# A change to a kernel

A Trainium2 kernel in Tile. Each change is traced through the code before it is run; then its result is given, and at the end why.

## The inputs

From the reference program:

~~~python
D_MODEL = 2048
BATCH = 1
SEQ = 256
DEPTH = 1
D_MIX = D_MODEL
HEAD_DIM = 64
NSA_HEADS = 16
NSA_KV_GROUPS = 2
NSA_REP = NSA_HEADS // NSA_KV_GROUPS
NSA_WIDTH = NSA_HEADS * HEAD_DIM
KV_WIDTH = NSA_KV_GROUPS * HEAD_DIM
CMP_BLOCK = 32
CMP_STRIDE = 16
CMP_HIDDEN = 256
SEL_BLOCK = 64
SEL_TOPK = 16
WINDOW = 512
Q_BLOCK = 128
FORCED_SCORE = 1.0e4
SSM_WIDTH = D_MIX - NSA_WIDTH
SSM_HEADDIM = 64
SSM_HEADS = SSM_WIDTH // SSM_HEADDIM
SSM_GROUPS = 4
SSM_REP = SSM_HEADS // SSM_GROUPS
SSM_STATE = 128
CONV_WIDTH = 4
CHUNK = 256
XBC_WIDTH = SSM_WIDTH + 2 * SSM_GROUPS * SSM_STATE
ROPE_THETA = 500000.0
ROT_DIM = HEAD_DIM // 4
N_EXPERT_GROUPS = 4
EXPERTS_PER_GROUP = 8
N_EXPERTS = N_EXPERT_GROUPS * EXPERTS_PER_GROUP
EXPERT_TOPK = 2
D_EXPERT = 512
MOE_BLOCK = 128
DEEPNORM_ALPHA = (2 * DEPTH) ** 0.25
DEEPNORM_BETA = (8 * DEPTH) ** -0.25
NORM_EPS = 1e-5
PROJ_WIDTHS = (NSA_WIDTH, 6 * KV_WIDTH, 3 * NSA_HEADS, SSM_WIDTH, XBC_WIDTH, SSM_HEADS)
~~~

## The kernel

This version passes the check below. Parts that the changes do not touch are left out, as marked.

~~~python
import math
from contextlib import ExitStack
import numpy as np
import concourse.bass as bass
import concourse.tile as tile
from concourse import mybir
from concourse._compat import with_exitstack
F32 = mybir.dt.float32
F32R = mybir.dt.float32r
BF16 = mybir.dt.bfloat16
I32 = mybir.dt.int32
AF = mybir.ActivationFunctionType
OP = mybir.AluOpType
X = mybir.AxisListType.X
PSUM = bass.MemoryType.PSUM
P = 128
T = 256
D = 2048
KT = D // P
NEG = -1.0e30
ALPHA = 2.0 ** 0.25
EPS = 1e-5
TINY = float(np.finfo(np.float32).tiny)
INV_FREQ = (np.float32(500000.0) ** (-np.arange(0, 16, 2, dtype=np.float32) / np.float32(16))).astype(np.float32)
# ... lines 25 to 27 left out
MAGIC = 12582912.0
NE = 32
CAP = 64
FE = 512
NBLK = 7
RAW = ("A", "B")
SPLIT = ("C", "D", "E")
XT_HI, XT_LO = (10, 11), "ACC"
QS, DXU = "F", "F"
KS = 16
YN, QHL = "G", ("G", 20)
XBC = (19, 20)
XTOK = (19, 20)
EARLY, CMP = 16, 19
CW1 = ("F", "G")
KHL = 20
ZS = 16
YS_HI, YS_LO = 10, 11
HP = (10, 11)
RT = 19
XGS = 19
RING = ((20, 16), "F", "H", "I", "G", "A", "B", "E", "C", "D", "ACC")
WORK = 23
CHUNKS = ["a", "kv", "q0", "q1", "x0", "x1", "x2", "x3", "z0", "z1"]
COLUMNS = [("conv_w", 64), ("conv_b", 16), ("ssm_norm_w", 8), ("cmp_k_b1", 2), ("cmp_v_b1", 2),
           ("cmp_k_pe", 16), ("cmp_v_pe", 16), ("ln1_g", 16), ("ln1_b", 16)]
def bcast_rows(ap, n=P):
    return bass.AP(tensor=ap.tensor, offset=ap.offset, ap=[[0, n]] + [list(d) for d in ap.ap])
@with_exitstack
def block_kernel(ctx: ExitStack, tc: tile.TileContext, I: dict, out: bass.AP):
    nc = tc.nc
    pe, dve, act, pool = nc.tensor, nc.vector, nc.scalar, nc.gpsimd
    consts = ctx.enter_context(tc.tile_pool(name="consts", bufs=1))
    big = ctx.enter_context(tc.tile_pool(name="big", bufs=1))
    ps = ctx.enter_context(tc.tile_pool(name="ps", bufs=1, space=PSUM))
    ctx.enter_context(tc.manual_schedule())
    BANKS = {"acc": 3, "s": 2, "t": 2, "o": 1}
    def bank(tag, name, dt=F32):
        return ps.tile([P, 512], dt, name=name, tag=tag, bufs=BANKS[tag])
    extra = {}
    def slot(i, name, dt=F32):
        if isinstance(i, str):
            return (extra[0] if i in "HI" else big).tile([P, 4096], dt, name=name, tag=f"d{i}")
        return (extra[0] if i > 20 else big).tile([P, 2048], dt, name=name, tag=f"s{i}")
    def halves(t):
        return [t[:, :2048], t[:, 2048:]]
    def f(ap):
        return ap.bitcast(F32)
    x_raw = [slot(XTOK[h], f"xraw{h}") for h in range(2)]
    def load_x(c):
        nc.sync.dma_start(x_raw[c // 2][:, 1024 * (c % 2):1024 * (c % 2) + 1024], I["x_t"][c])
    early = slot(EARLY, "early")
    ident = consts.tile([P, P], F32, name="ident")
    dve.memset(ident, 1.0)
    pool.affine_select(ident, ident, pattern=[[1, P]], compare_op=OP.is_equal, fill=0.0, base=0,
                       channel_multiplier=-1)
    fctx = ExitStack()
    fr = fctx.enter_context(tc.tile_pool(name="front", bufs=1))
    wk = fctx.enter_context(tc.tile_pool(name="fwork", bufs=2))
    pos_i = fr.tile([P, 2], I32, name="pos_i")
    nc.scalar.dma_start(pos_i, I["positions"][0].rearrange("(a p) -> p a", p=P))
    posc_i = fr.tile([16, 1], I32, name="posc_i")
# ... lines 90 to 92 left out
    heads = fr.tile([P, 48], F32, name="heads")
    dtb, nega, dsk = [heads[:, 16 * j:16 * j + 16] for j in range(3)]
    columns = fr.tile([P, 284], F32, name="columns")
    pcol, cw2v = columns[:, :156], columns[:, 156:].rearrange("p (k c) -> p k c", k=2)
    off, at = {}, 0
# ... lines 98 to 100 left out
    def load_small():
        nc.scalar.dma_start(heads, bcast_rows(I["heads"]))
        nc.scalar.dma_start(columns, I["columns"])
    def load_small2():
        nc.sync.dma_start(ln1.rearrange("p j k -> p (j k)"), I["ln1_pk"])
    identb = fr.tile([P, P], BF16, name="identb")
    identr = fr.tile([P, P], F32R, name="identr")
    maskb = fr.tile([P, P], BF16, name="maskb")
# ... lines 109 to 116 left out
    tri = fr.tile([P, T], F32, name="tri")
# ... lines 118 to 120 left out
    cm01 = fr.tile([P, 2, 16], F32, name="cm01")
# ... lines 122 to 124 left out
    blockm = fr.tile([P, 8], F32, name="blockm")
# ... lines 126 to 142 left out
    ones = consts.tile([P, P], F32, name="ones")
    dve.memset(ones, 1.0)
    onesb = consts.tile([P, P], BF16, name="onesb")
    dve.memset(onesb, 1.0)
    strictb = consts.tile([P, P], BF16, name="strictb")
# ... lines 148 to 150 left out
    epsc = consts.tile([P, 1], F32, name="epsc")
    dve.memset(epsc, EPS)
    slots = consts.tile([P, P], F32, name="slots")
    pool.iota(slots, pattern=[[1, P]], base=1, channel_multiplier=0, allow_small_or_imprecise_dtypes=True)
    desc = consts.tile([P, NE], F32, name="desc")
    pool.iota(desc, pattern=[[-1, NE]], base=NE, channel_multiplier=0, allow_small_or_imprecise_dtypes=True)
    bi = consts.tile([P, 8], F32, name="bi")
    pool.iota(bi, pattern=[[1, 8]], base=0, channel_multiplier=0, allow_small_or_imprecise_dtypes=True)
    ln1 = consts.tile([P, 2, KT], F32, name="ln1")
    dve.tensor_copy(identb, ident)
    dve.tensor_copy(identr, ident)
    cmneg = fr.tile([P, 2, 16], F32, name="cmneg")
    dve.tensor_scalar(cmneg, cm01, -1.0, -NEG, op0=OP.add, op1=OP.mult)
    ohr = fr.tile([64, 16], F32R, name="ohr")
# ... lines 165 to 167 left out
    NP = len(pieces)
    raws, splits = {}, {}
    def load(i):
        if i >= NP:
            return
        n, w, k4 = pieces[i]
        if i % 2 == 0:
            raws["t"] = halves(slot(RAW[i // 2 % 2], f"raw{i}"))
        t = raws["t"][i % 2][:, :4 * w]
        nc.sync.dma_start(t, I["w_a"][i] if n == "a" else I["w_dense"][i - 4])
        raws[i] = t.rearrange("p (k c) -> p k c", k=4)
    def split(i, half=None):
        if i >= NP:
            return
# ... lines 182 to 184 left out
        hi, lo = splits[i]
# ... lines 186 to 197 left out
    def split_x(c):
        raw = x_raw[c // 2].rearrange("p (k t) -> p k t", t=T)
        for j in range(2):
            k = slice(4 * (c % 2) + 2 * j, 4 * (c % 2) + 2 * j + 2)
            hi = xh[c // 2][:, k]
            act.copy(hi, raw[:, k])
            dve.tensor_tensor(xl[c // 2][:, k], raw[:, k], f(hi), op=OP.subtract)
    cw1, cw1t = [], {}
    def load_cw1(j):
        kv, h = j // 2, j % 2
        if h == 0:
            cw1.append([])
            cw1t[0] = halves(slot(CW1[kv], "cw1"))
        t = cw1t[0][h]
        nc.sync.dma_start(t, I["cmp_w1"][j])
        cw1[kv].append(t.rearrange("p (k c) -> p k c", c=256))
    cs = fr.tile([P, 2, 2, 8], F32, name="cs")
    csc = fr.tile([16, 1, 2, 8], F32, name="csc")
    def rope_table(tab, pos, n, cols, name):
        pf = fr.tile([n, cols, 1], F32, name=name + "_pf")
        dve.tensor_copy(pf[:, :, 0], pos)
        ang = wk.tile([n, cols, 2, 8], F32, name=name + "_ang", tag="qrt")
        for j in range(8):
            dve.tensor_scalar(ang[:, :, :, j], pf.to_broadcast([n, cols, 2]), float(INV_FREQ[j]), None, op0=OP.mult)
        k = wk.tile([n, cols, 2, 8], F32, name=name + "_k", tag="qrs")
# ... lines 223 to 233 left out
    def rope(dst, src, cos, sin, tmp):
        x1, x2 = src[..., 0:8], src[..., 8:16]
        dve.tensor_mul(tmp[..., 0:8], x2, sin)
        dve.tensor_mul(tmp[..., 8:16], x1, sin)
        dve.tensor_mul(dst[..., 0:8], x1, cos)
        dve.tensor_mul(dst[..., 8:16], x2, cos)
        dve.tensor_sub(dst[..., 0:8], dst[..., 0:8], tmp[..., 0:8])
        dve.tensor_add(dst[..., 8:16], dst[..., 8:16], tmp[..., 8:16])
    pacc = {}
    yh, yl = {}, {}
    def xk(tl, kt):
        return tl[kt // 8][:, kt % 8]
    def mm(i):
        n, w, k4 = pieces[i]
        hi, lo = splits.pop(i)
# ... lines 249 to 290 left out
    def half_done(i, n, last):
        split(i + 2, 1)
        if last and i < NP - 1:
            evac(n, 0, pacc[n][0])
        for fn, args in mid.get(i, []):
            fn(*args)
    cmp_ = {}
    gates = fr.tile([P, 2, 16, 3], F32, name="gates")
    dt = fr.tile([P, 2, 16], F32, name="dt")
    v_sb = fr.tile([P, 2, 2, P], F32, name="v_sb")
# ... lines 301 to 303 left out
    acc = {}
    stats = consts.tile([P, 2, 8, 6], F32, name="stats")
    def conv(q4, b, p):
        cw0, cb0 = off["conv_w"], off["conv_b"]
        col = lambda r, ct: pcol[:, r + ct:r + ct + 1]
        cts = [4 * q4 + 2 * b + j for j in range(2)]
        src = [p[:, j * T:(j + 1) * T] for j in range(2)]
        dst = [xbc[q4 // 2][:, ct % 8] for ct in cts]
        for j in range(2):
            act.activation(dst[j], src[j], AF.Identity, scale=col(cw0 + 48, cts[j]), bias=col(cb0, cts[j]))
        for s in (1, 2, 3):
            for j in range(2):
                dve.scalar_tensor_tensor(dst[j][:, s:], src[j][:, :T - s], col(cw0 + 16 * (3 - s), cts[j]),
                                         dst[j][:, s:], op0=OP.mult, op1=OP.add)
    def evac_q(n, a, pq):
        p = pq.rearrange("p (h d) -> p h d", d=64)
        if a == 0:
            qhl[n] = slot(QHL[int(n[1])], "qhl", F32R)[:, :2048].rearrange("p (a h u d) -> p a h u d", a=2, h=8, u=2)
        qr = wk.tile([P, 8, 64], F32, name="qr", tag="w2")
        act.activation(qr, p, AF.Copy, scale=0.125)
        tmp = wk.tile([P, 8, 16], F32, name="qrt")
        src = wk.tile([P, 8, 16], F32, name="qrs")
        dve.tensor_scalar(src, p[:, :, 0:16], 0.125, None, op0=OP.mult)
        rope(qr, src, cs[:, a, 0:1, :].to_broadcast([P, 8, 8]), cs[:, a, 1:2, :].to_broadcast([P, 8, 8]), tmp)
        qrs[n, a] = qr
    def split_q(n, a):
        qr, qh = qrs.pop((n, a)), qhl[n][:, a]
        act.copy(qh[:, :, 0], qr)
        dve.tensor_tensor(qh[:, :, 1], qr, f(qh[:, :, 0]), op=OP.subtract)
    def evac(n, a, pb):
# ... lines 334 to 340 left out
        elif n == "kv":
# ... lines 342 to 345 left out
            kr = wk.tile([P, 2, 2, 64], F32, name="kr", tag="w2")
            act.copy(kr, pk)
            dve.tensor_copy(v_sb[:, a], p[:, :, 1, :])
            tmp = wk.tile([P, 2, 2, 16], F32, name="krt", tag="qrt")
# ... lines 350 to 368 left out
        else:
# ... lines 370 to 373 left out
            else:
                dve.tensor_add(acc[a][:, s], acc[a][:, s], pb)
                for h in range(2):
                    dve.bn_stats(stats[:, a, 2 * c + h], acc[a][:, 512 * c + 256 * h:512 * c + 256 * h + 256])
    def final_sums(cut, a, p):
        h = cut.start // 256
        v = acc[a][:, 1536 + cut.start:1536 + cut.stop]
        dve.tensor_add(v, v, p)
        if h == 1 and a == 0:
            for b in range(2):
                sums_t(3, b, (0, 1))
        dve.bn_stats(stats[:, a, 6 + h], v)
    dta = fr.tile([P, 2, 16], F32, name="dta")
    nacs = fr.tile([P, 2, 16], F32, name="nacs")
    acr = fr.tile([64, T], F32R, name="acr")
    def gates_dt():
        gf = gates.rearrange("p a h c -> p (a h c)")
        act.activation(gf, gf, AF.Exp, scale=-1.0)
        dve.tensor_scalar(gf, gf, 1.0, None, op0=OP.add)
        dve.reciprocal(gf, gf)
        dneg = fr.tile([P, 2, 16], F32, name="dneg")
# ... lines 395 to 404 left out
    def decay_sums():
# ... lines 406 to 414 left out
        zero = wk.tile([64, T], F32, name="zero", tag="w1")
# ... lines 416 to 420 left out
    kcr = fr.tile([P, 2, 2, 16], F32R, name="kcr")
# ... lines 422 to 439 left out
    def cmp_hidden():
        ph = bank("t", "p_hid")[:, :256]
        for i in range(8):
            for kv in range(2):
                for j in range(2):
                    q = 32 * (2 * kv + j)
                    pe.matmul(ph[q:q + 32], kb[kv][:, 2 * i + j].rearrange("p g c -> p (g c)"),
                              cw1[kv][i // 4][:, (2 * i + j) % 8], start=(i == 0), stop=(i == 7),
                              skip_group_check=True)
        hs = wk.tile([P, 256], F32, name="hs", tag="w1")
        act.copy(hs, ph)
        cmp_[1] = hs
    def cmp_gelu():
# ... lines 453 to 457 left out
        for kv in range(2):
            b0 = off["cmp_k_b1" if kv == 0 else "cmp_v_b1"]
            ht = fr.tile([P, 2, 2, 16], F32, name=f"hidT{kv}")
# ... lines 461 to 465 left out
    def cmp_keys():
# ... lines 467 to 473 left out
        tmpc = fr.tile([16, 2, 16], F32, name="kct")
# ... lines 475 to 478 left out
    def cmp_keys_t():
        kc2 = cmp_[2]
        pkt = bank("t", "p_kct")[:, :32].rearrange("p (g c) -> p g c", g=2)
        for g in range(2):
            pe.transpose(pkt[:, g], kc2[:, g].rearrange("p u d -> p (u d)"), ident[:16, :16])
        dve.tensor_copy(kcr[:, :, 0], pkt)
        dve.tensor_tensor(kcr[:, :, 1], pkt, f(kcr[:, :, 0]), op=OP.subtract)
    vcb, pcT = {}, {}
    def cmp_values_rep(g):
        vcb["rep"] = wk.tile([P, 2, 8, 16], F32, name="rep", tag="w1")
        dve.tensor_copy(vcb["rep"], hidT[1][:, :, g, None, :].to_broadcast([P, 2, 8, 16]))
    def cmp_values(g):
        rep = vcb.pop("rep")
        vcb[g] = fr.tile([P, 8, 64], F32, name=f"vcb{g}")
        pvc = bank("t", "p_vc")[:, :64]
        for m in range(2):
            pe.matmul(pvc, rep[:, m].rearrange("p r c -> p (r c)"), cw2v[:, m], start=(m == 0), stop=(m == 1))
        dve.tensor_tensor(vcb[g], pvc[:, None, :].to_broadcast([P, 8, 64]),
                          blockm[:, :, None].to_broadcast([P, 8, 64]), op=OP.mult)
    ks_ = {}
    qs = {}
    def keys_t(a):
        if a == 0:
            ks_[0] = slot(KS, "kst", F32R).rearrange("p (h y g t) -> p h y g t", h=2, y=2, g=2)
        for h in range(2):
            pt = bank("t", "p_kt", F32R)
            for j in range(4):
                pe.transpose(pt[:, j * P:(j + 1) * P], khl[0][:, a, h, j].rearrange("p u d -> p (u d)"), identr)
            (act.copy if h else dve.tensor_copy)(
                ks_[0][:, h, :, :, a * P:(a + 1) * P], f(pt).rearrange("p (y g t) -> p y g t", y=2, g=2))
    def queries_t(half, a):
        if a == 0 and half == 0:
            for i, t in enumerate(halves(slot(QS, "qs", F32R))):
                qs[i] = t.rearrange("p (h t) -> p h t", t=T)
        for j in range(2):
            pt = bank("t", "p_qt", F32R)
            for h in range(4):
                pe.transpose(pt[:, h * P:(h + 1) * P], qhl[f"q{half}"][:, a, 4 * j + h].rearrange("p u d -> p (u d)"),
                             identr)
            (act.copy if j else dve.tensor_copy)(
                qs[half][:, 4 * j:4 * j + 4, a * P:(a + 1) * P], f(pt).rearrange("p (h t) -> p h t", h=4))
    def cmp_scores(g):
        for a in range(2):
            psc = bank("t", "p_sc")[:, :256].rearrange("p (h u c) -> p h u c", h=8, u=2)
            for h in range(8):
                pe.matmul(psc[:, h], qs[g][:, h, a * P:(a + 1) * P], kcr[:, g].rearrange("p u c -> p (u c)"),
                          start=True, stop=True)
            sc = wk.tile([P, 8, 16], F32, name="sc")
            dve.tensor_tensor(sc, psc[:, :, 0], cmneg[:, a, None, :].to_broadcast([P, 8, 16]), op=OP.add)
            dve.tensor_tensor(sc, sc, psc[:, :, 1], op=OP.add)
            scs[g, a] = sc
    def cmp_softmax(g, a):
        sc = scs[g, a]
        mx = wk.tile([P, 8], F32, name="scm")
# ... lines 533 to 536 left out
        sm = wk.tile([P, 8], F32, name="scs")
# ... lines 538 to 543 left out
    def cmp_probs_t(g):
        pt = bank("t", "p_pct")
        for a in range(2):
            pe.transpose(pt[:, a * P:(a + 1) * P], scs[g, a].rearrange("p h c -> p (h c)"), ident)
        pcT[g] = fr.tile([P, T], F32, name="pcT")
        act.copy(pcT[g], pt[:, :T])
    PR, PT = {}, {}
    def scores(h):
        g, hh = h // 8, h % 8
        pr = wk.tile([P, 2, 2, T], F32, name="pr")
        nm = wk.tile([P, 2, 2], F32, name="nm")
        sm = wk.tile([P, 2, 2], F32, name="sm")
# ... lines 556 to 573 left out
    def probs_t(h):
        pr = PR.pop(h)
        PT[h] = wk.tile([P, 2, 384], F32, name="pT")
        for y in range(2):
            pt = bank("t", "p_pt")[:, :384]
            pe.transpose(pt[:, 0:P], pr[:, 0, y, 0:P], ident)
            pe.transpose(pt[:, P:2 * P], pr[:, 1, y, 0:P], ident)
            pe.transpose(pt[:, 2 * P:3 * P], pr[:, 1, y, P:2 * P], ident)
            (act.copy if y else dve.tensor_copy)(PT[h][:, y], pt)
# ... lines 583 to 599 left out
    def xbc_silu(h):
        v = xbc[h].rearrange("p c t -> p (c t)")
        act.activation(v, v, AF.Silu)
    def xs_t(j, a):
        if j == 0 and a == 0:
            dxs, u2 = halves(slot(DXU, "dxu"))
            ssm["dxs"] = dxs.rearrange("p (a h d) -> p a h d", a=2, d=64)
            ssm["u2"] = u2.rearrange("p (c t) -> p c t", t=T)
        pt = bank("t", "p_xs")
        for i in range(4):
            pe.transpose(pt[:, i * P:(i + 1) * P], xbc[0][:, 4 * j + i, a * P:(a + 1) * P], ident)
        dve.tensor_tensor(ssm["dxs"][:, a, 8 * j:8 * j + 8], pt.rearrange("p (h d) -> p h d", d=64),
                          dt[:, a, 8 * j:8 * j + 8, None].to_broadcast([P, 8, 64]), op=OP.mult)
    def decays(i):
        g = i // 2
        if i % 2 == 0:
# ... lines 616 to 618 left out
            cbm = wk.tile([P, 384], F32, name="cbm", tag="pT")
# ... lines 620 to 626 left out
        dc = wk.tile([P, 2, 384], F32, name="dc", tag="pr")
# ... lines 628 to 637 left out
        py = bank("o", "p_y")[:, :T]
# ... lines 639 to 648 left out
    def z_silu(h):
        z = zs_[0][:, 4 * h:4 * h + 4].rearrange("p c t -> p (c t)")
        act.activation(z, z, AF.Silu)
    def gate_z(g):
        u = ssm["u2"][:, 2 * g:2 * g + 2]
        dve.tensor_mul(u, u, zs_[0][:, 2 * g:2 * g + 2])
    def norm_squares(g):
        u2 = ssm["u2"]
        if g == 0:
            yh["1"] = slot(YS_HI, "ys_hi", F32R).rearrange("p (c t) -> p c t", t=T)
            yl["1"] = slot(YS_LO, "ys_lo", F32R).rearrange("p (c t) -> p c t", t=T)
        ssm["sq", g] = wk.tile([P, 2, T], F32, name="sq", tag="w2")
        act.activation(ssm["sq", g], u2[:, 2 * g:2 * g + 2], AF.Square)
    def norm_var(g):
        sq = ssm.pop(("sq", g))
        pv = bank("t", "p_var")[:, :T]
        for n in range(2):
            pe.matmul(pv, ones, sq[:, n], start=(n == 0), stop=(n == 1))
        rs = wk.tile([P, T], F32, name="rs", tag="w1")
        act.activation(rs, pv, AF.Sqrt, scale=1.0 / 256.0, bias=epsc)
        ssm["rs", g] = rs
    def group_norm(g):
        u2 = ssm["u2"]
        rs = ssm.pop(("rs", g))
        dve.reciprocal(rs, rs)
        nw0 = off["ssm_norm_w"]
        for i in (2 * g, 2 * g + 1):
            dve.scalar_tensor_tensor(u2[:, i], u2[:, i], pcol[:, nw0 + i:nw0 + i + 1], rs, op0=OP.mult, op1=OP.mult)
    def norm_split(g):
        s = slice(2 * g, 2 * g + 2)
        act.copy(yh["1"][:, s], ssm["u2"][:, s])
        dve.tensor_tensor(yl["1"][:, s], ssm["u2"][:, s], f(yh["1"][:, s]), op=OP.subtract)
    def reload_x():
        for a, t in enumerate(halves(slot("ACC", "acc"))):
            acc[a] = t
            nc.sync.dma_start(acc[a], I["x"][a * P:(a + 1) * P])
    rt = {}
    def load_router():
        t = slot(RT, "rt")
        rt["w"] = t[:, :576].rearrange("p (k c) -> p k c", c=36)
        rt["lts"] = t[:, 1744:2000]
        rt["at"] = [t[:, 576 + 512 * j:1088 + 512 * j].rearrange("p (k t) -> p k t", k=4) for j in range(2)]
        rt["bw"] = t[:, 1976:2048].rearrange("p (v c) -> p v c", v=2)
        rt["cw"] = t[:, 1672:1744].rearrange("p (v c) -> p v c", v=2)
        rt["b"] = t[:, 1600:1636]
        rt["sel"] = t[:, 1636:1672]
        nc.sync.dma_start(t[:, :576], I["w_router"])
        nc.sync.dma_start(rt["b"], bcast_rows(I["b_router"]))
    def router_weights():
        tmp = wk.tile([P, KT, 36], F32, name="rtt", tag="pr")
        dve.tensor_add(rt["sel"], ident[:, 0:36], ident[:, 64:100])
        pool.tensor_tensor(tmp, rt["w"], pcol[:, 140:156, None].to_broadcast([P, KT, 36]), op=OP.mult)
        dve.tensor_reduce(rt["bw"][:, 1], tmp.rearrange("p k c -> p c k"), axis=X, op=OP.add)
        pool.tensor_tensor(rt["w"], rt["w"], pcol[:, 124:140, None].to_broadcast([P, KT, 36]), op=OP.mult)
        dve.tensor_reduce(rt["bw"][:, 0], rt["w"].rearrange("p k c -> p c k"), axis=X, op=OP.add)
    def router_sums():
        pw = bank("t", "p_rw")[:, :72]
        pe.matmul(pw, ones, rt["bw"].rearrange("p v c -> p (v c)"), start=True, stop=True)
        dve.tensor_scalar(rt["cw"][:, 0], pw[:, :36], -1.0, None, op0=OP.mult)
        dve.tensor_tensor(rt["cw"][:, 1], pw[:, 36:], rt["b"], op=OP.add)
    def sums_t(c, a, ks=(0, 1, 2, 3)):
        pt = bank("t", "p_at")
        for k in ks:
            pe.transpose(pt[:, k * P:(k + 1) * P], acc[a][:, c * 512 + k * P:c * 512 + (k + 1) * P], ident)
        s = slice(ks[0], ks[-1] + 1)
        act.copy(rt["at"][a][:, s], pt.rearrange("p (k t) -> p k t", k=4)[:, s])
    def router(c, a, ks):
        for k in ks:
            pe.matmul(rt["lg"][:, a], rt["at"][a][:, k], rt["w"][:, 4 * c + k], start=False, stop=(k == 3),
                      skip_group_check=True)
    def router_t(c):
        if c == 0:
            rt["lt"] = bank("s", "p_lt")[:, :T]
        for k2, a, u in [(k2, a, u) for k2 in (0, 2) for a in range(2) for u in range(2)]:
            k = k2 + u
            pe.matmul(rt["lt"][64 * u:64 * u + 36, a * P:(a + 1) * P], rt["w"][:, 4 * c + k], rt["at"][a][:, k],
                      start=(c == 0 and k < 2 and a == 0), stop=(c == 2 and k > 1), skip_group_check=True)
    def router_back():
        lt = rt["lts"]
        dve.memset(lt, 0.0)
        for u in range(2):
            r = slice(64 * u, 64 * u + 36)
            (act.copy if u else dve.tensor_copy)(lt[r], rt["lt"][r])
    def router_sum():
        rt["lg"] = bank("s", "p_lg")[:, :72].rearrange("p (a c) -> p a c", a=2)
        for a in range(2):
            pe.matmul(rt["lg"][:, a], rt["lts"][:, a * P:(a + 1) * P], rt["sel"], start=(a == 0), stop=False,
                      skip_group_check=True)
    fill, mid = {}, {}
    def at_mid(i, fn, *args):
        mid.setdefault(i, []).append((fn, args))
    def at_piece(i, fn, *args):
        fill.setdefault(i, []).append((fn, args))
# ... lines 742 to 809 left out
    at_mid(55, router_sum)
    wgate, wup, wdown, wdown_last = I["w_gate"], I["w_up"], I["w_down"], I["w_down_last"]
    LASTP = NE // 2 - 1
    DOWN = [(512 * c, 512) for c in range(4)]
    DOWN_LAST = DOWN[:3] + [(1536, 256), (1792, 256)]
    GU = [(k, 4) for k in range(0, KT, 4)]
    def gu_pieces(nm, pr):
        return GU[:3] + [(12, 2), (14, 2)] if (nm, pr) == ("u", LASTP) else GU
    items = []
    for pr in range(NE // 2):
        gu = [(nm, src, pr, q) for nm, src in (("g", wgate), ("u", wup)) for q in gu_pieces(nm, pr)]
        dn = [("d", wdown, pr, q) for q in (DOWN_LAST if pr == LASTP else DOWN)]
        early_dn = len(RING) - 8
        if pr == LASTP:
            items.append(("row", None, pr, None))
        items += gu[:7] + dn[:early_dn] + gu[7:] + dn[early_dn:] if pr == 0 else gu + dn
    ring = {"next": 0, "tiles": {}, "free": list(RING)}
    def half_of(i):
        nm, _, _, q = items[i]
        return {2: q[0] // 2 % 2, 256: q[0] // 256 % 2}.get(q[1]) if nm != "row" else None
    def place(at, name):
        return [slot(j, name) for j in at] if isinstance(at, tuple) else [slot(at, name)]
    def ring_load(n=1):
        for i in range(ring["next"], min(ring["next"] + n, len(items))):
            nm, src, pr, q = items[i]
            half = half_of(i)
            if half == 1:
                at, ts = ring["open"]
            else:
# ... lines 839 to 841 left out
            ring["next"] = i + 1
            if nm == "row":
                t = ts[0]
                for at2, n2 in ((0, 3), (32, 2)):
                    nc.sync.dma_start(t[at2:at2 + n2, :2048], I["ln2_rows"][:n2])
                ring["tiles"][nm, pr, q] = ts, at
                continue
            if half is not None:
                t = ts[half] if len(ts) == 2 else halves(ts[0])[half]
                if nm == "d":
                    nc.sync.dma_start(t, wdown_last[half])
                else:
                    nc.sync.dma_start(t.rearrange("p (u x) -> p u x", u=2), src[pr, 3].rearrange(
                        "p (u x) -> p u x", u=2)[:, :, 2 * FE * half:2 * FE * half + 2 * FE])
                ts2 = [t[:, :1024], t[:, 1024:]]
            else:
                full = src[pr, q[0] // 512 if nm == "d" else q[0] // 4]
                if len(ts) == 2:
                    for u in range(2):
                        nc.sync.dma_start(ts[u], full[:, 2048 * u:2048 * u + 2048])
                    ts2 = ts
                else:
                    nc.sync.dma_start(ts[0], full)
                    ts2 = halves(ts[0])
            ring["tiles"][nm, pr, q] = [t.rearrange("p (f d) -> p f d", f=4) if nm == "d" else
                                        t.rearrange("p (k f) -> p k f", f=FE) for t in ts2], at
    def ring_take(*key):
        ts, at = ring["tiles"].pop(key)
        if at != "ACC" and not any(o == at for _, o in ring["tiles"].values()):
            ring["free"].append(at)
        return ts
    def ring_fill():
        while ring["next"] < len(items) and (ring["free"] or half_of(ring["next"]) == 1):
            ring_load()
# ... lines 876 to 880 left out
    for i in range(NP):
# ... lines 882 to 887 left out
        if i == 48:
            fctx.close()
            extra[0] = ctx.enter_context(tc.tile_pool(name="extra", bufs=1))
            mo = ctx.enter_context(tc.tile_pool(name="moe", bufs=1))
            mw = ctx.enter_context(tc.tile_pool(name="mwork", bufs=1))
            gb1 = mo.tile([8, 512], F32, name="gb1", tag="gb1")
            nc.sync.dma_start(gb1, I["ln1_rows"])
            descf = mo.tile([P, NE], F32, name="descf")
# ... lines 896 to 899 left out
    def norm_stats(st, name):
        mv = mo.tile([P, 2, 2], F32, name="mv" + name)
        for a in range(2):
            dve.bn_aggr(mv[:, a], st[:, a])
        rstd = mo.tile([P, 2], F32, name="rstd" + name)
        act.activation(rstd, mv[:, :, 1], AF.Sqrt, bias=epsc)
        dve.reciprocal(rstd, rstd)
        nmr = mo.tile([P, 2], F32, name="nmr" + name)
        return mv[:, :, 0], rstd, nmr
    lg = mo.tile([P, 2, 36], F32, name="lg")
# ... lines 910 to 914 left out
    alid = mo.tile([8, 8], F32, name="alid")
# ... lines 916 to 929 left out
    RES = {}
    def res_rows(j, tag="acc"):
        RES[j] = bank(tag, "p_row")
        pe.matmul(RES[j], alid[:, j:j + 1].to_broadcast([8, P]), gb1, start=True, stop=True)
    FIRST = (0, 1)
    for j in FIRST:
        res_rows(j)
    def residual(j, a):
        c = j % 4
        v = acc[a][:, 512 * c:512 * c + 512]
        if j < 4:
            t = v if c in FIRST else bank("acc", "p_rt")
            dve.tensor_tensor(t.rearrange("p (q k) -> p q k", k=KT), hv[a][:, 32 * c:32 * c + 32],
                              RES[j].rearrange("p (q k) -> p q k", k=KT), op=OP.mult)
            if c not in FIRST:
                dve.tensor_add(v, v, t)
        else:
            dve.tensor_tensor(v, v, RES[j], op=OP.add)
    def small_t(name, shape, dt_=F32):
        return mo.tile([P] + list(shape), dt_, name=name)
# ... lines 950 to 981 left out
    R = small_t("R", [2, NE])
    dve.scalar_tensor_tensor(R, prk[:, 0:2], 1.0, Mb, op0=OP.add, op1=OP.mult)
    SEL, SW = {}, {}
    def one_hots(pr):
        S = mw.tile([P, 2, P], F32, name="S", bufs=2)
        dve.tensor_tensor(S.rearrange("p a (u s) -> p a u s", u=2), slots[:, None, None, :CAP].to_broadcast([P, 2, 2, CAP]),
                          R[:, :, 2 * pr:2 * pr + 2, None].to_broadcast([P, 2, 2, CAP]), op=OP.is_equal)
        SEL[pr] = S
    def gather(dst, S, c, tags=("t",)):
        pgs = [bank(t, "p_g") for t in tags]
        at = lambda k: pgs[k * len(tags) // 4][:, k * P:(k + 1) * P]
        for k in range(4):
            for a in range(2):
                pe.matmul(at(k), hpm[a][:, 4 * c + k], S[:, a], start=(a == 0), stop=(a == 1))
        for k in range(4):
            kk = 4 * c + k
            if c % 2:
                act.activation(dst[:, kk], at(k), AF.Identity, scale=ln1[:, 0, kk:kk + 1], bias=ln1[:, 1, kk:kk + 1])
            else:
                dve.tensor_scalar(dst[:, kk], at(k), ln1[:, 0, kk:kk + 1], ln1[:, 1, kk:kk + 1], op0=OP.mult, op1=OP.add)
    def weights_t(pr):
        S = SEL.pop(pr)
# ... lines 1004 to 1009 left out
        swT = mw.tile([P, T], F32R, name="swT")
        wsl = mw.tile([P, 1], F32, name="wsl")
        act.copy(swT, pt[:, :T])
        for u in range(2):
            act.copy(wsl[64 * u:64 * u + 64], pt[64 * u:64 * u + 64, T + u:T + u + 1])
        SW[pr] = swT, wsl
    def weighted(py, wsl, i):
        w = py.shape[-1]
        hi, lo = [WK[0][:, 512 * j:512 * j + w] for j in (i % 2, 2 + i % 2)]
        act.activation(hi, py, AF.Copy, scale=wsl)
        dve.scalar_tensor_tensor(lo, py, wsl, f(hi), op0=OP.mult, op1=OP.subtract)
        return hi, lo
    def combine(swT, ys, lo, w, fin=None, init=False):
        s = slice(lo, lo + w)
        for a in range(2):
            pc = bank("acc", "p_co")[:, :w]
            for y, part in enumerate(ys):
                pe.matmul(pc, swT[:, a * P:(a + 1) * P], part, start=(y == 0), stop=(y == 1))
            if init:
                dve.tensor_copy(acc[a][:, s], pc)
            else:
                dve.tensor_add(acc[a][:, s], acc[a][:, s], pc)
            if fin:
                for h in range(lo, lo + w, 512 if lo < 1536 else 256):
                    stats2_of(a, h, acc[a][:, h:h + (512 if lo < 1536 else 256)])
                dve.tensor_mul(vg[a][:, s], acc[a][:, s], gb["g"][:, s])
    def stats2_of(a, lo, v):
        dve.bn_stats(st2[:, a, lo // 512 if lo < 1792 else 4], v)
    def sums_first(lo, w):
        pcs = [bank("acc", "p_co")[:, :w] for _ in range(2)]
        for a in range(2):
            pe.matmul(pcs[a], ident, acc[a][:, lo:lo + w], start=True, stop=False)
        return pcs
    def combine_last(pcs, swT, ys, lo, w):
        for y, part in enumerate(ys):
            for a in range(2):
                pe.matmul(pcs[a], swT[:, a * P:(a + 1) * P], part, start=False, stop=(y == 1))
        for a in range(2):
            stats2_of(a, lo, pcs[a])
            act.copy(acc[a][:, lo:lo + w], pcs[a])
    def hidden(pg, pu, xg, early=None):
        am, aT = xg[:, 8:12], xg[:, 12:16]
        parts = 2 if early is not None else 1
        n = 4 // parts
        sg = am.rearrange("p k s -> p (k s)")
        if early is None:
            act.activation(sg, pg, AF.Silu)
        else:
            sg = early
        for i in range(parts):
            s = slice(i * n, i * n + n)
            c = slice(i * n * P, (i + 1) * n * P)
            dve.tensor_mul(am[:, s].rearrange("p k s -> p (k s)"), sg[:, c], pu[:, c])
        yield
        for i in range(parts):
            pt = bank("acc" if i else "o", "p_ht")
            s = slice(i * n, i * n + n)
            for q in range(i * n, i * n + n):
                pe.transpose(pt[:, q * P:(q + 1) * P], am[:, q], ident)
            act.copy(aT[:, s], pt.rearrange("p (q s) -> p q s", q=4)[:, s])
        yield aT
    WK = {}
# ... lines 1072 to 1095 left out
    def block_table():
# ... lines 1097 to 1128 left out
        dve.tensor_scalar(base, base, float(P), float(CAP), op0=OP.mult, op1=OP.add)
    gb = {}
    vg = {}
    mv2 = mo.tile([P, 2, 2], F32, name="mv2")
    rstd2 = mo.tile([P, 2], F32, name="rstd2")
    nmr2 = mo.tile([P, 2], F32, name="nmr2")
    nhi = mo.tile([P, 2], F32R, name="nhi")
    cols = mo.tile([P, 2, 34], F32, name="cols")
    def split_rows2():
        raw, gb["g"] = halves(ring["tiles"].pop(("row", LASTP, None))[0][0])
        gb["rows"], t = halves(slot(ring["free"].pop(0), "gb2", F32R))
        gb["rowl"], gb["both"] = t[:, :T], t[:, T:T + P]
        dve.memset(f(gb["rows"])[:34], 0.0)
        act.copy(gb["rows"][0:3], raw[0:3])
        act.copy(gb["rows"][32:34], raw[32:34])
        dve.memset(cols, 0.0)
        for r in (1, 33):
            dve.memset(cols[:, :, r:r + 1], 1.0)
        dve.memset(f(gb["both"])[:34], 0.0)
        for r in (0, 32):
            dve.memset(f(gb["both"])[r:r + 1], 1.0)
        dve.tensor_tensor(gb["rows"][32:34], raw[32:34], f(gb["rows"])[32:34], op=OP.subtract)
    def rows2(j):
        p = bank("acc", "p_row")
        s = slice(512 * j, 512 * j + 512)
        pe.matmul(p, gb["both"][:34], gb["rows"][:34, s], start=True, stop=True)
        act.copy(gb["g"][:, s], p)
    def stats2(between=None):
        for a in range(2):
            dve.bn_aggr(mv2[:, a], st2[:, a])
        act.activation(rstd2, mv2[:, :, 1], AF.Sqrt, bias=epsc)
        dve.reciprocal(rstd2, rstd2)
        dve.scalar_tensor_tensor(nmr2, mv2[:, :, 0], -1.0, rstd2, op0=OP.mult, op1=OP.mult)
        dve.tensor_copy(nhi, nmr2)
        dve.tensor_copy(cols[:, :, 0], f(nhi))
        dve.tensor_copy(cols[:, :, 32], f(nhi))
        dve.tensor_sub(cols[:, :, 2], nmr2, f(nhi))
        p = bank("t", "p_rl")[:, :T]
        for a in range(2):
            pe.matmul(p[:34, a * P:(a + 1) * P], cols[:, a], ident, start=True, stop=True)
        act.copy(gb["rowl"][:34], p[:34])
        if between:
            between()
    def count_blocks():
        gb["n"] = nc.values_load(tabi[0:1, 8:9], min_val=0, max_val=NBLK)
    st2 = mo.tile([P, 2, 5, 6], F32, name="st2")
    one_hots(0)
    dve.tensor_copy(cnt, prk[:, 2])
    xg = slot(XGS, "xg").rearrange("p (k s) -> p k s", s=P)
    gather(xg, SEL[0], 0, ("t", "o"))
    ring_fill()
    besides = {(0, "g", 0): [(gather, xg, SEL[0], 1), (gather, xg, SEL[0], 2)], (0, "g", 1): [(gather, xg, SEL[0], 3)],
               (0, "u", 0): [(weights,)],
               (1, "u", 0): [(block_table,)], (8, "u", 2): [(count_blocks,)],
               (LASTP, "u", 0): [(split_rows2,)]}
    for pr in range(NE // 2):
        besides.setdefault((pr, "u", 1), []).append((weights_t, pr))
    for j in range(2, 8):
        besides[j, "g", 0] = [(res_rows, j)]
        besides[j, "g", 1] = [(residual, j, 0)]
        besides[j, "g", 2] = [(residual, j, 1)]
    for j in range(4):
        besides.setdefault((LASTP, "u", (2, 2.5)[j // 2]), []).append((rows2, j))
    for pr in range(NE // 2):
        pg, pu = bank("s", "p_gate"), bank("s", "p_up")
# ... lines 1194 to 1212 left out
        xg = slot(XGS, "xg").rearrange("p (k s) -> p k s", s=P)
# ... lines 1214 to 1220 left out
        if pr < LASTP:
            gather(xg, SEL[pr + 1], 1)
        if pr == 0:
            acc[0], acc[1] = halves(slot("ACC", "sum"))
            for j in FIRST:
                for a in range(2):
                    residual(j, a)
        late = None
        for i, (lo, w) in enumerate(DOWN_LAST if pr == LASTP else DOWN):
            tl = ring_take("d", pr, (lo, w))
            py = bank("t" if pr == LASTP or i in (1, 2) else "acc", "p_dn")[:, :w]
            for q in range(4):
                for u in range(2):
                    pe.matmul(py[64 * u:64 * u + 64, :], aT[:, q, 64 * u:64 * u + 64], tl[u][:, q], start=(q == 0),
                              stop=(q == 3), skip_group_check=True)
            ring_fill()
            ys = weighted(py, SW[pr][1], i)
            if late:
                combine(*late)
            if pr < LASTP and i in (0, 3):
                gather(xg, SEL[pr + 1], 2 + (i == 3))
            late = (SW[pr][0], ys, lo, w, pr == LASTP, pr == 0 and i not in FIRST)
        if pr < LASTP:
            combine(*late)
        else:
            pcs = sums_first(*late[2:4])
            combine_last(pcs, *late[:4])
            s = slice(late[2], late[2] + late[3])
            def last_vg():
                for a in range(2):
                    dve.tensor_mul(vg[a][:, s], pcs[a], gb["g"][:, s])
            stats2(last_vg)
        SW.pop(pr)
    OVER = [at for at in ring["free"] if isinstance(at, str)][:4]
    ov = mw
    over = tc.If(gb["n"] > 0, preferred_fallthrough_block=False)
    with over:
        with tc.For_i(0, gb["n"], 1) as b:
            pair = nc.values_load(tabi[0:1, bass.ds(b, 1)], engines=[mybir.EngineType.SP], min_val=0, max_val=LASTP)
            member = nc.values_load(tabi[:, 9:17][0:1, bass.ds(b, 1)], engines=[mybir.EngineType.SP], min_val=0, max_val=1)
            def piece(src, i):
                return src[bass.ds(pair, 1), i].rearrange("o p (u x) -> p (o u) x", u=2)[:, bass.ds(member, 1)].rearrange(
                    "p u x -> p (u x)")
            indb = ov.tile([P, NE], F32, name="indb")
            dve.tensor_copy(indb, ind[:, bass.ds(b, 1), :].rearrange("p o e -> p (o e)"))
            baseb = ov.tile([P, 1], F32, name="baseb")
            dve.tensor_copy(baseb, base[:, bass.ds(b, 1)])
            S = ov.tile([P, 2, P], F32, name="oS", tag="S", bufs=2)
            rs = ov.tile([P, 2, 2], F32, name="ors")
            for a in range(2):
                t1 = ov.tile([P, NE], F32, name="ot1")
# ... lines 1272 to 1285 left out
            swT = ov.tile([P, T], F32R, name="oswT", tag="swT")
            wsl = ov.tile([P, 1], F32, name="owsl", tag="wsl")
# ... lines 1288 to 1291 left out
            for src, pp in ((wgate, pg), (wup, pu)):
                for q in range(4):
# ... lines 1294 to 1297 left out
                    for k in range(4):
                        kk = 4 * q + k
                        pe.matmul(pp, xg[:, kk], t[:, k], start=(kk == 0), stop=(kk == KT - 1))
            hid = hidden(pg, pu, slot(XGS, "oam").rearrange("p (k s) -> p k s", s=P))
            next(hid)
            aT = next(hid)
            for c in range(4):
                t = slot(OVER[n % 4], "w_o")[:, :2048]
                n += 1
                nc.sync.dma_start(t, piece(wdown, c))
                t = t.rearrange("p (f d) -> p f d", f=4)
                py = bank("acc", "p_dn")
                for q in range(4):
                    pe.matmul(py, aT[:, q], t[:, q], start=(q == 0), stop=(q == 3))
                ys = weighted(py, wsl, c)
                combine(swT, ys, 512 * c, 512, True)
            stats2()
    units = [(a, slice(512 * c, 512 * c + 512)) for c in range(4) for a in range(2)]
    tags = ["acc"] * 3 + ["s"] * 2 + ["t"] * 2 + ["o"]
    rows = []
    for (a, s), tag in zip(units, tags):
        rows.append(bank(tag, "p_n"))
        pe.matmul(rows[-1], gb["rowl"][:34, a * P:(a + 1) * P], gb["rows"][:34, s], start=True, stop=True)
    for (a, s), row in zip(units, rows):
        dve.scalar_tensor_tensor(acc[a][:, s], vg[a][:, s], rstd2[:, a:a + 1], row, op0=OP.mult, op1=OP.add)
        nc.sync.dma_start(out[0][a * P:(a + 1) * P, s], acc[a][:, s])
_INS = ['x', 'positions', 'w_in', 'cmp_k_pe', 'cmp_k_w1', 'cmp_k_b1', 'cmp_k_w2', 'cmp_v_pe', 'cmp_v_w1',
        'cmp_v_b1', 'cmp_v_w2', 'conv_w', 'conv_b', 'dt_bias', 'a_log', 'd_skip', 'ssm_norm_w', 'w_out', 'ln1_g',
        'ln1_b', 'w_router_group', 'b_router_group', 'w_router_expert', 'b_router_expert', 'w_gate', 'w_up',
        'w_down', 'ln2_g', 'ln2_b']
def _laid_out(inputs):
    v = {name: np.asarray(inputs[name]) for name in _INS}
    flat = lambda name: v[name].reshape(-1)
    rows = lambda m: m.reshape(-1, 4, P, m.shape[1]).transpose(0, 2, 1, 3).reshape(-1, P, 4 * m.shape[1])
    w_in, w_out, x = v["w_in"][0], v["w_out"][0], v["x"][0]
    a = {"x": x, "positions": v["positions"], "x_t": rows(np.ascontiguousarray(x.T))}
    a["w_a"] = rows(np.concatenate([w_in[:, 1024:1280], w_in[:, 1792:1840], w_in[:, 4912:4928]], axis=1))
    at = {"kv": 1280, "q0": 0, "q1": 512, "z0": 1840, "z1": 2352}
    at.update({f"x{j}": 2864 + 512 * j for j in range(4)})
    dense = [rows(w_in[:, at[n]:at[n] + 512]) for n in CHUNKS[1:]]
    dense += [rows(w_out[1024 * h:1024 * h + 1024, 512 * c:512 * c + 512]) for h in range(2) for c in range(4)]
    a["w_dense"] = np.concatenate(dense)
    k_tiles = lambda m: m.reshape(-1, P, m.shape[1]).transpose(1, 0, 2).reshape(P, -1)
    a["cmp_w1"] = np.stack([k_tiles(v[n][0][1024 * h:1024 * h + 1024]) for n in ("cmp_k_w1", "cmp_v_w1") for h in range(2)])
    a["cmp_w2"] = k_tiles(v["cmp_k_w2"][0])
    cols = np.concatenate([flat(n) for n, _ in COLUMNS]).reshape(-1, P).T
    a["columns"] = np.concatenate([cols, k_tiles(v["cmp_v_w2"][0])], axis=1)
    a["heads"] = np.concatenate([flat("dt_bias"), flat("a_log"), flat("d_skip")])
    a["w_router"] = k_tiles(np.concatenate([v["w_router_group"][0], v["w_router_expert"][0]], axis=1))
# ... lines 1347 to 1349 left out
    a["ln2_rows"] = np.stack([flat("ln2_g"), flat("ln2_b"), flat("ln2_g")])
    pairs = lambda m: m.reshape(-1, 2, *m.shape[1:]).transpose(0, 2, 3, 1, 4).reshape(len(m) // 2, m.shape[1], P, -1)
    for name in ("w_gate", "w_up"):
        a[name] = pairs(v[name][0].reshape(NE, P, 4, 4 * FE).transpose(0, 2, 1, 3))
    down = v["w_down"][0].reshape(NE, 4, P, D).transpose(0, 2, 1, 3)
    cut = lambda m, n: m.reshape(len(m), P, 4, n, D // n).transpose(0, 3, 1, 2, 4).reshape(len(m), n, P, -1)
    a["w_down"], a["w_down_last"] = pairs(cut(down, 4)), pairs(cut(down[-2:], 8))[0, 6:]
    return {name: np.ascontiguousarray(m) for name, m in a.items()}
def kernel(**inputs):
    import concourse.bacc as bacc
    from concourse.bass_utils import run_bass_kernel_spmd
    nc = bacc.Bacc("TRN2", target_bir_lowering=False, num_devices=1, dynamic_dma_scratch_size=1024)
    arrays, aps = {}, {}
    for name, a in _laid_out(inputs).items():
        arrays["in_" + name] = a
        aps[name] = nc.dram_tensor("in_" + name, a.shape, mybir.dt.from_np(a.dtype), kind="ExternalInput").ap()
    out = nc.dram_tensor("out", (1, T, D), F32, kind="ExternalOutput").ap()
    with tile.TileContext(nc) as tc:
        block_kernel(tc, aps, out)
    r = run_bass_kernel_spmd(nc, [arrays], core_ids=[0])
    return r.results[0]["out"]
~~~

## The check

Each version is built for the chip and then run in the instruction-level simulator with its race detector on. The run must end, and the outputs must be finite and agree with the reference within bounds. A version can fail by a data race, a semaphore race, a deadlock, NaN or inf, wrong values, a read of memory that it has not written, or a refusal by the build. The simulator fills memory that was never written with NaN and refuses most reads of bytes that still belong to an earlier tile. Tile gives a tile its slot at its first write; tiles of one tag take their slots in the order in which the code first writes them, while other ready work may be reordered; a deadlock over slots is found when the kernel is built. The race detector takes semaphore waits and drains, with what follows from them, as order. Queue order serves between TensorE's matmuls and transposes, except in the row-tile case below; on another engine it does not order a compute instruction's write after an earlier compute instruction's read, whatever the distance. It also counts as data races, when nothing orders them, two engines on one PSUM bank and 32-partition quadrant, reads included; two matmuls from different row tiles of one tiling mode into one bank and quadrant; and two Pool instructions in which different Q7 cores both read or both write the same 16 partitions, the cores being counted from each operand's start partition. A wait on an engine's compute instruction covers its earlier compute instructions. Most reads of SBUF or PSUM bytes last written under another tensor's name are refused, padding included.

## Change 1, to the kernel above

~~~diff
--- before.py
+++ after.py
@@ -1,5 +1,6 @@
 import math
 from contextlib import ExitStack
+from functools import partial
 import numpy as np
 import concourse.bass as bass
 import concourse.tile as tile
@@ -811,7 +812,7 @@
     wgate, wup, wdown, wdown_last = I["w_gate"], I["w_up"], I["w_down"], I["w_down_last"]
     LASTP = NE // 2 - 1
     DOWN = [(512 * c, 512) for c in range(4)]
-    DOWN_LAST = DOWN[:3] + [(1536, 256), (1792, 256)]
+    DOWN_LAST = DOWN[:2] + [(c, 256) for c in range(1024, D, 256)]
     GU = [(k, 4) for k in range(0, KT, 4)]
     def gu_pieces(nm, pr):
         return GU[:3] + [(12, 2), (14, 2)] if (nm, pr) == ("u", LASTP) else GU
@@ -849,7 +850,7 @@
             if half is not None:
                 t = ts[half] if len(ts) == 2 else halves(ts[0])[half]
                 if nm == "d":
-                    nc.sync.dma_start(t, wdown_last[half])
+                    nc.sync.dma_start(t, wdown_last[(q[0] - 1024) // 256])
                 else:
                     nc.sync.dma_start(t.rearrange("p (u x) -> p u x", u=2), src[pr, 3].rearrange(
                         "p (u x) -> p u x", u=2)[:, :, 2 * FE * half:2 * FE * half + 2 * FE])
@@ -1030,23 +1031,35 @@
             else:
                 dve.tensor_add(acc[a][:, s], acc[a][:, s], pc)
             if fin:
-                for h in range(lo, lo + w, 512 if lo < 1536 else 256):
-                    stats2_of(a, h, acc[a][:, h:h + (512 if lo < 1536 else 256)])
+                n = 512 if lo < 1024 else 256
+                for h in range(lo, lo + w, n):
+                    stats2_of(a, h, acc[a][:, h:h + n])
                 dve.tensor_mul(vg[a][:, s], acc[a][:, s], gb["g"][:, s])
     def stats2_of(a, lo, v):
-        dve.bn_stats(st2[:, a, lo // 512 if lo < 1792 else 4], v)
-    def sums_first(lo, w):
-        pcs = [bank("acc", "p_co")[:, :w] for _ in range(2)]
-        for a in range(2):
-            pe.matmul(pcs[a], ident, acc[a][:, lo:lo + w], start=True, stop=False)
-        return pcs
-    def combine_last(pcs, swT, ys, lo, w):
+        dve.bn_stats(st2[:, a, lo // 512 if lo < 1024 else lo // 256 - 2], v)
+    CO = {}
+    def sums_first(c):
+        CO[c] = [bank(t, "p_cs") for t in {1: ("s", "s"), 2: ("acc", "acc"), 3: ("acc", "o")}[c]]
+        for a in range(2):
+            pe.matmul(CO[c][a], ident, acc[a][:, 512 * c:512 * c + 512], start=True, stop=False,
+                      skip_group_check=True)
+    def combine_last(swT, ys, lo, w, scale=True):
+        ps_ = [t[:, lo % 512:lo % 512 + w] for t in CO[lo // 512]]
         for y, part in enumerate(ys):
             for a in range(2):
-                pe.matmul(pcs[a], swT[:, a * P:(a + 1) * P], part, start=False, stop=(y == 1))
-        for a in range(2):
-            stats2_of(a, lo, pcs[a])
-            act.copy(acc[a][:, lo:lo + w], pcs[a])
+                pe.matmul(ps_[a], swT[:, a * P:(a + 1) * P], part, start=False, stop=(y == 1), skip_group_check=True)
+        for a in range(2):
+            stats2_of(a, lo, ps_[a])
+        if scale:
+            scale_last(lo, w)
+            if lo % 512 + w == 512:
+                sums_back(lo // 512)
+    def scale_last(lo, w):
+        for a in range(2):
+            dve.tensor_mul(vg[a][:, lo:lo + w], CO[lo // 512][a][:, lo % 512:lo % 512 + w], gb["g"][:, lo:lo + w])
+    def sums_back(c):
+        for a in range(2):
+            act.copy(acc[a][:, 512 * c:512 * c + 512], CO[c][a])
     def hidden(pg, pu, xg, early=None):
         am, aT = xg[:, 8:12], xg[:, 12:16]
         parts = 2 if early is not None else 1
@@ -1132,7 +1145,6 @@
     mv2 = mo.tile([P, 2, 2], F32, name="mv2")
     rstd2 = mo.tile([P, 2], F32, name="rstd2")
     nmr2 = mo.tile([P, 2], F32, name="nmr2")
-    nhi = mo.tile([P, 2], F32R, name="nhi")
     cols = mo.tile([P, 2, 34], F32, name="cols")
     def split_rows2():
         raw, gb["g"] = halves(ring["tiles"].pop(("row", LASTP, None))[0][0])
@@ -1158,11 +1170,11 @@
             dve.bn_aggr(mv2[:, a], st2[:, a])
         act.activation(rstd2, mv2[:, :, 1], AF.Sqrt, bias=epsc)
         dve.reciprocal(rstd2, rstd2)
+        both = lambda t: t[:, :, None].to_broadcast([P, 2, 2])
+        dve.scalar_tensor_tensor(cols[:, :, 0:33:32].bitcast(F32R), both(mv2[:, :, 0]), -1.0, both(rstd2), op0=OP.mult,
+                                 op1=OP.mult)
         dve.scalar_tensor_tensor(nmr2, mv2[:, :, 0], -1.0, rstd2, op0=OP.mult, op1=OP.mult)
-        dve.tensor_copy(nhi, nmr2)
-        dve.tensor_copy(cols[:, :, 0], f(nhi))
-        dve.tensor_copy(cols[:, :, 32], f(nhi))
-        dve.tensor_sub(cols[:, :, 2], nmr2, f(nhi))
+        dve.tensor_sub(cols[:, :, 2], nmr2, cols[:, :, 0])
         p = bank("t", "p_rl")[:, :T]
         for a in range(2):
             pe.matmul(p[:34, a * P:(a + 1) * P], cols[:, a], ident, start=True, stop=True)
@@ -1171,7 +1183,7 @@
             between()
     def count_blocks():
         gb["n"] = nc.values_load(tabi[0:1, 8:9], min_val=0, max_val=NBLK)
-    st2 = mo.tile([P, 2, 5, 6], F32, name="st2")
+    st2 = mo.tile([P, 2, 6, 6], F32, name="st2")
     one_hots(0)
     dve.tensor_copy(cnt, prk[:, 2])
     xg = slot(XGS, "xg").rearrange("p (k s) -> p k s", s=P)
@@ -1236,25 +1248,34 @@
             ring_fill()
             ys = weighted(py, SW[pr][1], i)
             if late:
-                combine(*late)
-            if pr < LASTP and i in (0, 3):
-                gather(xg, SEL[pr + 1], 2 + (i == 3))
-            late = (SW[pr][0], ys, lo, w, pr == LASTP, pr == 0 and i not in FIRST)
-        if pr < LASTP:
-            combine(*late)
-        else:
-            pcs = sums_first(*late[2:4])
-            combine_last(pcs, *late[:4])
-            s = slice(late[2], late[2] + late[3])
-            def last_vg():
-                for a in range(2):
-                    dve.tensor_mul(vg[a][:, s], pcs[a], gb["g"][:, s])
-            stats2(last_vg)
+                late()
+            if pr < LASTP:
+                if i in (0, 3):
+                    gather(xg, SEL[pr + 1], 2 + (i == 3))
+            elif i < 3:
+                sums_first(i + 1)
+            if pr < LASTP or i == 0:
+                late = partial(combine, SW[pr][0], ys, lo, w, pr == LASTP, pr == 0 and i not in FIRST)
+            else:
+                late = partial(combine_last, SW[pr][0], ys, lo, w, lo < 1536)
+        late()
+        if pr == LASTP:
+            stats2(partial(scale_last, 1536, 512))
+            sums_back(3)
         SW.pop(pr)
     OVER = [at for at in ring["free"] if isinstance(at, str)][:4]
     ov = mw
-    over = tc.If(gb["n"] > 0, preferred_fallthrough_block=False)
-    with over:
+    def second_norm():
+        units = [(a, slice(512 * c, 512 * c + 512)) for c in range(4) for a in range(2)]
+        tags = ["t"] * 2 + ["s"] * 2 + ["acc"] * 3 + ["o"]
+        rows = []
+        for (a, s), tag in zip(units, tags):
+            rows.append(bank(tag, "p_n"))
+            pe.matmul(rows[-1], gb["rowl"][:34, a * P:(a + 1) * P], gb["rows"][:34, s], start=True, stop=True)
+        for (a, s), row in zip(units, rows):
+            dve.scalar_tensor_tensor(vg[a][:, s], vg[a][:, s], rstd2[:, a:a + 1], row, op0=OP.mult, op1=OP.add)
+            nc.sync.dma_start(out[0][a * P:(a + 1) * P, s], vg[a][:, s])
+    with tc.If(gb["n"] > 0, preferred_fallthrough_block=False) as arms:
         with tc.For_i(0, gb["n"], 1) as b:
             pair = nc.values_load(tabi[0:1, bass.ds(b, 1)], engines=[mybir.EngineType.SP], min_val=0, max_val=LASTP)
             member = nc.values_load(tabi[:, 9:17][0:1, bass.ds(b, 1)], engines=[mybir.EngineType.SP], min_val=0, max_val=1)
@@ -1312,15 +1333,9 @@
                 ys = weighted(py, wsl, c)
                 combine(swT, ys, 512 * c, 512, True)
             stats2()
-    units = [(a, slice(512 * c, 512 * c + 512)) for c in range(4) for a in range(2)]
-    tags = ["acc"] * 3 + ["s"] * 2 + ["t"] * 2 + ["o"]
-    rows = []
-    for (a, s), tag in zip(units, tags):
-        rows.append(bank(tag, "p_n"))
-        pe.matmul(rows[-1], gb["rowl"][:34, a * P:(a + 1) * P], gb["rows"][:34, s], start=True, stop=True)
-    for (a, s), row in zip(units, rows):
-        dve.scalar_tensor_tensor(acc[a][:, s], vg[a][:, s], rstd2[:, a:a + 1], row, op0=OP.mult, op1=OP.add)
-        nc.sync.dma_start(out[0][a * P:(a + 1) * P, s], acc[a][:, s])
+            second_norm()
+    with arms.Else():
+        second_norm()
 _INS = ['x', 'positions', 'w_in', 'cmp_k_pe', 'cmp_k_w1', 'cmp_k_b1', 'cmp_k_w2', 'cmp_v_pe', 'cmp_v_w1',
         'cmp_v_b1', 'cmp_v_w2', 'conv_w', 'conv_b', 'dt_bias', 'a_log', 'd_skip', 'ssm_norm_w', 'w_out', 'ln1_g',
         'ln1_b', 'w_router_group', 'b_router_group', 'w_router_expert', 'b_router_expert', 'w_gate', 'w_up',
@@ -1353,7 +1368,7 @@
         a[name] = pairs(v[name][0].reshape(NE, P, 4, 4 * FE).transpose(0, 2, 1, 3))
     down = v["w_down"][0].reshape(NE, 4, P, D).transpose(0, 2, 1, 3)
     cut = lambda m, n: m.reshape(len(m), P, 4, n, D // n).transpose(0, 3, 1, 2, 4).reshape(len(m), n, P, -1)
-    a["w_down"], a["w_down_last"] = pairs(cut(down, 4)), pairs(cut(down[-2:], 8))[0, 6:]
+    a["w_down"], a["w_down_last"] = pairs(cut(down, 4)), pairs(cut(down[-2:], 8))[0, 4:]
     return {name: np.ascontiguousarray(m) for name, m in a.items()}
 def kernel(**inputs):
     import concourse.bacc as bacc
~~~

### Trace

1. The hunks, in order.
- Imports `partial`.
- `DOWN_LAST` becomes (0,512), (512,512), (1024,256), (1280,256), (1536,256), (1792,256).
- The half load indexes `wdown_last[(q[0] - 1024) // 256]`.
- `combine` and `stats2_of` get new widths and `st2` indices. New `CO`, `sums_first(c)` (tags s/s, acc/acc, acc/o), `combine_last`, `scale_last`, `sums_back`.
- `nhi` is removed.
- `stats2` writes `cols` columns 0 and 32 through an F32R view.
- `st2` grows to 6 records.
- The down loop uses deferred calls. `second_norm` writes `vg` in place and stores it.
- `second_norm` is called inside `For_i` and in `Else`.
- `w_down_last` keeps pieces 4 to 7.

2. Do ring halves and weights match? `half_of` gives 1024//256%2 = 0, 1280 → 1, 1536 → 0, 1792 → 1. The indices are 0, 1, 2, 3. `cut(down[-2:], 8)` makes 256-column pieces, and `[0, 4:]` starts at column 1024 with four pieces of 2·4·256 = 2048 elements, one half each. The lines that set `ring["open"]` are left out. `ring_fill` loads half 1 even with no free place. So when (1024,256) is taken, `any(o == at ...)` still finds (1280,256), and the place is freed one trip later. Places used: 2 + 2 = 4, as 3 + 1 before.

3. Are the `st2` records complete? lo = 0 → 0, 512 → 1, 1024 → 4−2 = 2, 1280 → 3, 1536 → 4, 1792 → 5. Each of the six is written once. In the overflow loop `combine(..., 512 * c, 512, True)` uses n = 512 for c = 0, 1 and n = 256 for c = 2, 3, which gives h = 1024, 1280, 1536, 1792 and the same six records. How `bn_aggr` weighs records of unequal width, the Trainium skill does not say. The mix moves from 3×512 + 2×256 to 2×512 + 4×256, and together the records cover 2048 columns exactly once.

4. PSUM slots at pr = 15 (acc 3, s 2, t 2, o 1; `py` is always "t").
- i=0: `sums_first(1)` takes both "s". `pg` was last read by the Silu activation and `pu` by `hidden`'s multiply, and both precede `aT`.
- i=1: `combine` of chunk 0 takes two "acc". `sums_first(2)` takes the third, then the slot of the first `p_co`, released by a DVE add traced earlier.
- i=2: `combine_last(512, 512)`, `scale_last`, `sums_back(1)`. `sums_first(3)` takes the second `p_co` slot, and "o", released by `act.copy(aT...)`.
- i=3: `combine_last(1024)`; 0+256 ≠ 512, no copy back.
- i=4: `combine_last(1280)`; 256+256 = 512, so `sums_back(2)`.
- i=5: `combine_last(1536, scale=False)`. The final `late()` handles 1792.
All three "acc" slots are held from i=2 to i=4, and nothing else asks for "acc" there, since `gather` is under `pr < LASTP` and `combine` is only the i=0 partial. `stats2` takes "t" after `weighted` has read `py`. Every wait is on an earlier instruction, so no cycle forms.

5. Do the half groups accumulate? `sums_first` writes all 512 columns with `start=True`. The Trainium skill, "PSUM — Partial Sum Buffer", states that such a matmul sets the bits of the columns it writes, that `last_mm` leaves the bits alone, and that a matmul without the first flag adds where the bit is set. Each `CO` tile owns its bank, so no other start clears it. Columns 0:256 and later 256:512 both add onto the seed. The seed `acc[a][:, 512c:512c+512]` is complete after pr = 14. `sums_back(c)` overwrites it only after the PE has read it.

6. Bank conflicts? DVE reads `CO[2][a][:, 0:256]` at i=3, and the PE writes `[256:512]` at i=4. The same page warns that disjoint columns of one bank collide. Both accesses are in one tile, and Tile serializes same-bank pairs of two engines within a tensor. That also orders `bn_stats`/`scale_last` on DVE against `sums_back` on ACT. All new matmuls have operands starting at partition 0, so no second row tile appears. Each `tensor_mul` has one PSUM input only.

7. `weighted` buffers for i up to 5: columns 512·(i%2) and 512·(2+i%2). Piece i is consumed by `late()` in trip i+1, before trip i+2 rewrites the pair. Same tile `WK[0]`, so the write-after-read is tracked.

8. Is `vg` fully written? Chunk 0 comes from `combine` with `fin`. Ranges 512:1024, 1024:1280 and 1280:1536 come from `scale_last` (lo < 1536). Range 1536:2048 comes from `partial(scale_last, 1536, 512)`, reading `CO[3][a][:, 0:512]` after both halves. `gb["g"]` is written by `rows2` in the up phase. The allocation of `vg` is left out.

9. `cols`. The slice `0:33:32` names columns 0 and 32, shape [P,2,2], matching `both(...)`. Inputs `mv2` and `rstd2` are in SBUF from partition 0. The element size stays 4 bytes and the tensor name stays `cols`, so the later F32 reads are under the writing name. Column 2 = `nmr2` − column 0, so columns 0 + 2 equal `nmr2` whatever the rounding. Against `rows` 0 (g hi), 1 (b hi), 2 (g hi), 32 (g lo), 33 (b lo) the sum is nmr·g + b. The removed copies were DVE only; the PE matmul still depends on the DVE writes to `cols`. Whether the builder accepts a stepped, bitcast output is not visible in the printed lines.

10. `second_norm()` is indented with `stats2()`, so it runs on every trip b. Does the in-place write spoil trip b+1? Trip 0 normalises `vg` and stores it. Trip 1 adds into `acc`, which `second_norm` no longer writes, and `dve.tensor_mul(vg[a][:, s], acc[a][:, s], gb["g"][:, s])` rebuilds all four chunks. The last trip stores the full result. `acc` is current on entry through `sums_back(1..3)` and chunk 0's add. Repeated stores to `out` and the rewrite of `vg` after a store are separated by the loop's drain and barrier, with Tile placing the DMA waits.

11. Banks in `second_norm`: t2 + s2 + acc3 + o1 = 8, each tag at its count. The first "t" rows depend on `rowl`, whose copy releases `p_rl`. `CO[3]` is last read by `sums_back(3)`, before the `If`. `arms.Else()` follows its `If` directly. With n = 0 the `Else` arm reads `rowl`, `rstd2` and `vg` as written before the `If`. `st2` grows by 48 bytes a partition and `nhi` goes.

12. Weighing. No step led to a failure. The riskiest new access is the second half group written into a `CO` bank that DVE has just read. It is closed by the full-width `start=True` seed in `sums_first` and by both accesses lying in one tile. What remains is builder behaviour: the stepped F32R view and output stores inside both arms. The version is expected to pass.

Verdict before the run: it passes the check (chance of passing: 73 in 100).

### Result

The version passed the check. It also gave the right result on a Trainium2 chip.

## Why change 1 passed

A near version deadlocked:

~~~text
DeadlockException: Deadlock detected!
Tile p_sw_8342 (needed by I-8237, BassTileLoopBlock from kernel.py::1278) is waiting for a slot of tag 'o' of pool 'ps' (bufs=1); all of that tag's slots are held by p_cs_8153.
If the tiles on a line above must be live at the same time, raise bufs= for their tag or give some of them another tag.
  line 1381, in kernel: with tile.TileContext(nc) as tc:
~~~

From that version to this one:

~~~diff
--- before.py
+++ after.py
@@ -1053,11 +1053,12 @@
         if scale:
             scale_last(lo, w)
+            if lo % 512 + w == 512:
+                sums_back(lo // 512)
     def scale_last(lo, w):
         for a in range(2):
             dve.tensor_mul(vg[a][:, lo:lo + w], CO[lo // 512][a][:, lo % 512:lo % 512 + w], gb["g"][:, lo:lo + w])
-    def sums_back():
-        for c in CO:
-            for a in range(2):
-                act.copy(acc[a][:, 512 * c:512 * c + 512], CO[c][a])
+    def sums_back(c):
+        for a in range(2):
+            act.copy(acc[a][:, 512 * c:512 * c + 512], CO[c][a])
     def hidden(pg, pu, xg, early=None):
         am, aT = xg[:, 8:12], xg[:, 12:16]
@@ -1261,4 +1262,5 @@
         if pr == LASTP:
             stats2(partial(scale_last, 1536, 512))
+            sums_back(3)
         SW.pop(pr)
     OVER = [at for at in ring["free"] if isinstance(at, str)][:4]
@@ -1272,8 +1274,7 @@
             pe.matmul(rows[-1], gb["rowl"][:34, a * P:(a + 1) * P], gb["rows"][:34, s], start=True, stop=True)
         for (a, s), row in zip(units, rows):
-            dve.scalar_tensor_tensor(acc[a][:, s], vg[a][:, s], rstd2[:, a:a + 1], row, op0=OP.mult, op1=OP.add)
-            nc.sync.dma_start(out[0][a * P:(a + 1) * P, s], acc[a][:, s])
+            dve.scalar_tensor_tensor(vg[a][:, s], vg[a][:, s], rstd2[:, a:a + 1], row, op0=OP.mult, op1=OP.add)
+            nc.sync.dma_start(out[0][a * P:(a + 1) * P, s], vg[a][:, s])
     with tc.If(gb["n"] > 0, preferred_fallthrough_block=False) as arms:
-        sums_back()
         with tc.For_i(0, gb["n"], 1) as b:
             pair = nc.values_load(tabi[0:1, bass.ds(b, 1)], engines=[mybir.EngineType.SP], min_val=0, max_val=LASTP)
@@ -1333,5 +1334,5 @@
                 combine(swT, ys, 512 * c, 512, True)
             stats2()
-        second_norm()
+            second_norm()
     with arms.Else():
         second_norm()
~~~

The weak place is the lifetime of the six `CO` banks. `sums_first` takes both "s" slots, all three "acc" slots (two for c = 2, one for c = 3) and the only "o" slot. A tile whose accesses all stand before the `If` holds its slot until the last of them. In the passing version `sums_back(lo // 512)` copies chunks 1 and 2 out when `lo % 512 + w == 512` (lo = 512 and 1280), and `sums_back(3)` runs directly after `stats2(partial(scale_last, 1536, 512))`. Every reader of `CO` therefore precedes the `tc.If`, and the overflow loop and `second_norm` find the banks free.

The near version called `sums_back()` inside the `If` arm, just before `For_i`. The message names the result: `p_sw_8342`, needed by the loop block I-8237, waits for tag 'o' (bufs=1), held by `p_cs_8153`. The only `p_cs` tile on "o" is `CO[3][1]`, from `3: ("acc", "o")`. The message shows the slot still held although the copy was traced ahead of the loop; likely a tile allocated outside the `If` and last read inside it is released only when the whole `If` ends. The rule comes from the message and the code. The `p_sw` allocation lies in left-out lines.

The half groups add correctly because `sums_first` seeds all 512 columns with `start=True`; the chip run gave right values.

The trace in hindsight. The forecast was right. Step 11 decided it: "`CO[3]` is last read by `sums_back(3)`, before the `If`"; step 4 placed `sums_back(1)` and `sums_back(2)`. Step 12 ranked the half group as the riskiest access, while the near run points to the `CO` slot lifetime; the overflow loop's own bank requests, such as `p_sw`, were not traced. Steps 2 (`ring["open"]`), 4 (the `hidden` call) and 8 (`vg` allocation) rested on left-out lines; step 10's store ordering across trips was assumed. The pass settles that the build accepts the stepped F32R output and stores in both arms, and that the unequal `st2` records give values within bounds. Whether the run took n > 1 trips is not shown.

To carry over. When a change keeps PSUM tiles live up to a `tc.If` whose body allocates the same tags, find each tile's last reader and check that it stands before the `If`, starting with tags of `bufs=1`.
